# A change to a kernel

A Trainium2 kernel in raw Bass. Each change is traced through the code before it is run; then its result is given, and at the end why.

## The inputs

From the reference program:

~~~python
D_MODEL = 1024
BATCH = 1
SEQ = 1024
DEPTH = 2
DEC_BATCH = 8
DEC_SEQ = 4
PAST_LEN = 4096
PAGE_SIZE = 128
N_MIXERS = 2
N_ATTN_LAYERS = (DEPTH + 1) // 2
N_MLSTM_LAYERS = DEPTH // 2
N_META = 16
EPS = 1e-6
ATT_HEADS = 16
ATT_KV_HEADS = 4
ATT_GROUP = ATT_HEADS // ATT_KV_HEADS
ATT_HEAD_DIM = D_MODEL // ATT_HEADS
WINDOW = 128
ATT_BLOCK = 128
NUM_BUCKETS = 32
MAX_DISTANCE = 128
ML_HEADS = 4
ML_DK = (D_MODEL // 2) // ML_HEADS
ML_DV = D_MODEL // ML_HEADS
ML_CHUNK = 64
GATE_SOFTCAP = 15.0
D_FF = 4 * D_MODEL
kernel_name = "hybrid_swa_sink_mlstm_decoder_step"
~~~

The reference program's inputs, by name, type and shape:

~~~text
x_prompt: float32 [1, 1024, 1024]
x_sample: float32 [8, 4, 1024]
cache_k: float32 [1, 8, 128, 4, 64]
cache_v: float32 [1, 8, 128, 4, 64]
state_C: float32 [1, 8, 4, 128, 256]
state_n: float32 [1, 8, 4, 128]
state_m: float32 [1, 8, 4]
meta_tokens: float32 [16, 1024]
rel_table: float32 [32, 16]
norm_mix: float32 [2, 1024]
norm_mlp: float32 [2, 1024]
attn_w_qkv: float32 [1, 1024, 1536]
attn_q_norm: float32 [1, 64]
attn_k_norm: float32 [1, 64]
attn_sinks: float32 [1, 16]
attn_w_o: float32 [1, 1024, 1024]
mlstm_w_in: float32 [1, 1024, 3072]
mlstm_w_gate: float32 [1, 1024, 8]
mlstm_b_gate: float32 [1, 8]
mlstm_out_norm: float32 [1, 1024]
mlstm_w_out: float32 [1, 1024, 1024]
mlp_w_up: float32 [2, 1024, 4096]
mlp_w_down: float32 [2, 4096, 1024]
~~~

## The kernel

This version passes the check below. Parts that the changes do not touch are left out, as marked.

~~~python
from contextlib import ExitStack
import numpy as np
import concourse.bass as bass
from concourse import mybir
F32 = mybir.dt.float32
F32R = mybir.dt.float32r
ACT = mybir.ActivationFunctionType
ALU = mybir.AluOpType
AX = mybir.AxisListType.X
P = 128
D = 1024
KC = D // P
SEQ, META, NB, NS = 1024, 16, 8, 4
SAMPLE = NB * NS
BLK = 128
NBLK = SEQ // BLK
# ... lines 17 to 22 left out
TILES = NBLK + 1
LAST = SAMPLE + META
EPS = 1e-6
QH, KH, HD, WIN = 16, 4, 64, 128
# ... lines 27 to 122 left out
def build(nc, a, out, scratch):
    with ExitStack() as ctx:
        R0 = 16512
        R1 = R0 + 37024
# ... lines 127 to 129 left out
        WHI = RAW + 16384
        WLO = WHI + 16384
        R4 = WLO + 16384
        BUF = 4320
        R5 = R4 + 2 * BUF + 1088
# ... lines 135 to 139 left out
        def at(name, offset, shape, dt=F32):
            return nc.alloc_sbuf_tensor_at(name, shape, dt, offset=offset)
# ... lines 142 to 173 left out
        bias = at("bias", R0 + 8608 + 9216, [P, QH, 2 * BLK])
# ... lines 175 to 182 left out
        sinks = at("sinks", at_c + 160, [P, QH])
        nsinks = at("nsinks", at_c + 224, [P, QH])
# ... lines 185 to 199 left out
        def sem(name):
            return ctx.enter_context(nc.semaphore(name))
# ... lines 202 to 208 left out
        out_ready = sem("out_ready")
        out_free = sem("out_free")
# ... lines 211 to 215 left out
        qk_sum, qk_ln, qk_rstd, qk_normed = sem("qk_sum"), sem("qk_ln"), sem("qk_rstd"), sem("qk_normed")
# ... lines 217 to 253 left out
        V_LAST = 11
# ... lines 255 to 307 left out
        def norm_hi_act(act, m, f, x, h_hi):
            t = norm_cols(m)
            nc.scalar.activation(h_hi[:, f, t], x[:, f, t], ACT.Copy,
                                 scale=gains[:, gain_of[m], f:f + 1]).then_inc(norm_hi, 1)
# ... lines 312 to 383 left out
        def norm_rstd_act(act, m):
            r, w = (rstd1(), TG1) if m == 3 else (rstd[:, :, :], TG)
            acc_hi_act(act, m)
            for g in range(3):
                act.wait_ge(norm_summed, 3 * m + g + 1)
                nc.scalar.activation(r[:, g, :], ps[:, norm_bank(m, g), 0:w], ACT.Ln, scale=1.0 / D,
                                     bias=eps[:, 0:1]).then_inc(norm_ln, 1)
            act.wait_ge(norm_ln, 3 * m + 3)
            nc.scalar.activation(r, r, ACT.Exp, scale=-0.5).then_inc(norm_rstd, 1)
        def times_rstd(dst, n, scale=1.0, rows=slice(0, P), w=TG):
# ... lines 394 to 591 left out
        def first_units_dve(dve):
# ... lines 593 to 619 left out
            dve.wait_ge(out_ready, 2)
# ... lines 621 to 661 left out
        def v_edge_pool(pool, half):
            if half:
                pool.wait_ge(vt_ready, 3)
                pool.wait_ge(out_free, V_LAST + 1)
            else:
                pool.wait_ge(out_free, 1)
# ... lines 668 to 676 left out
        def qkv_side_pe(pe, u, g):
# ... lines 678 to 683 left out
            if u >= V_UNITS:
# ... lines 685 to 687 left out
                nc.tensor.matmul(o, head_ones_r[:, :], hsq_lo[:, g * TG:g * TG + TG], start=False, stop=True
                                 ).then_inc(qk_sum, 1)
            else:
                pe.wait_ge(out_free, u + 1)
# ... lines 692 to 703 left out
        def qkv_side_act(act, u, groups=range(3)):
            for g in groups:
                s = 3 * (u - V_UNITS) + g
                act.wait_ge(qk_sum, s + 1)
# ... lines 708 to 711 left out
                nc.scalar.activation(head_rstd[:, g, :], ps[:, side_bank(3 * u + g), 0:TG], ACT.Ln,
                                     scale=1.0 / HD, bias=eps[:, 0:1]).then_inc(qk_ln, 1)
# ... lines 714 to 716 left out
        def qkv_act(act):
            for u in range(1, 12):
# ... lines 719 to 726 left out
                if V_UNITS <= u < V_LAST:
                    act.wait_ge(out_free, u + 1)
                    if u > V_UNITS:
                        act.wait_ge(qk_sum, 3 * (u - V_UNITS))
# ... lines 731 to 755 left out
        def qkv_dve(dve):
            for u in range(2, 12):
# ... lines 758 to 763 left out
                dve.wait_ge(out_ready, u + 1)
                if u == V_LAST:
                    dve.wait_ge(qk_normed, 3 * (V_LAST - V_UNITS))
# ... lines 767 to 802 left out
        def v_cross(sp, gp):
            if gp == 0:
                sp.wait_ge(v_taken, 3)
                sp.wait_ge(t_done, 2)
# ... lines 807 to 829 left out
        line = at("line", R0 + 35232, [QH, LINE])
        s_bias = at("s_bias", R1, [P, WIN + NS])
# ... lines 832 to 838 left out
        def head_of(step, k):
            return 8 * (step // 2) + 4 * (k % 2) + 2 * (step % 2) + k // 2
# ... lines 841 to 846 left out
        def bias_read(sp):
# ... lines 848 to 850 left out
            for p0 in range(0, P, COPIES):
                c0, e0, e_src = (0, 3 * HD, 0) if p0 < HD else (HD, 0, 3 * HD)
                for to, src, w in ((c0, c0, 3 * HD), (e0, e_src, HD)):
                    sp.dma_start(bias[p0:p0 + COPIES, :, to:to + w],
                                 line_src(BLK - 1 - p0 + src, [[LINE - 1, COPIES], [BLK * LINE, QH], [1, w]])
                                 ).then_inc(att_in, 16)
        NG = 4 * TILES
        P_BUFS = 4
# ... lines 859 to 878 stand in the diff
        def p_buf(n):
# ... lines 880 to 896 stand in the diff
            return 4 * step + 2 * (k % 2) + k // 2
        def main_at(k):
            return HD * (k % 2)
        def edge_at(k):
            return BLK * (1 - k % 2)
        def scores_of(n, k):
            return ps[:, 2 * (n % 2) + k % 2, 2 * BLK * (k // 2):2 * BLK * (k // 2) + SEEN]
        def bias_of(n, step, k):
            h = head_of(step, k)
            if n % TILES == 0:
                return bias[0:META, h, BLK:BLK + META]
            return bias[:, h, 0:SEEN] if k % 2 else bias[:, h, HD:HD + SEEN]
        def block_of(n):
            step, b = divmod(n, TILES)
            return (COL_M, META, step, b) if b == 0 else (BLK * (b - 1), BLK, step, b)
# ... lines 912 to 914 left out
        def att_block_scores_pe(n):
            qc, nq, step, b = block_of(n)
            gp, ip = divmod(step, 2)
            for i in range(2):
                for half, par, to, kc, w in ((0, 1, 0, -BLK, SEEN), (1, 0, 0, -HD, SEEN), (1, 1, HD, -HD, BLK),
                                             (0, 0, 0, -HD, BLK), (1, 1, 0, HD, HD), (0, 0, BLK, -BLK, HD)):
                    rows, qs = slice(HD * par, HD * par + HD), slice(HD * half, HD * half + HD)
                    last = nc.tensor.matmul(scores_of(n, 2 * i + par)[qs, to:to + w],
                                            q[rows, 4 * gp + 2 * ip + i, qc:qc + BLK][:, qs],
                                            kn[rows, gp, qc + kc:qc + kc + w], start=True, stop=True)
            return last
        def att_scores_pe(pe, n):
            qc, nq, step, b = block_of(n)
            gp, ip = divmod(step, 2)
            if n == 1:
                pe.wait_ge(pool_made, 4)
            if n >= 2:
                pe.wait_ge(s_taken, n - 1)
            if b >= 2:
                att_block_scores_pe(n).then_inc(s_done, 1)
                return
            for k in range(4):
                rows = slice(HD * (k % 2), HD * (k % 2) + HD)
                lhsT = q[rows, 4 * gp + 2 * ip + k // 2, qc:qc + nq]
                if b == 0:
                    last = nc.tensor.matmul(scores_of(n, k)[0:nq, 0:nq], lhsT, kn[rows, gp, qc:qc + nq],
# ... lines 941 to 943 left out
                if b == 1:
                    nc.tensor.matmul(o[:, 0:HD - META], ones[rows, :], unseen[rows, 0:HD - META], start=True, stop=True)
                    nc.tensor.matmul(o[:, HD - META:HD], lhsT, kn[rows, gp, COL_M:COL_M + META], start=True, stop=True)
                    nc.tensor.matmul(o[:, HD:BLK], lhsT, kn[rows, gp, qc:qc + HD], start=True, stop=True)
            if b:
                for half, kc in enumerate((qc - BLK, qc + HD)):
                    for k in range(4):
# ... lines 951 to 955 left out
                        else:
                            last = nc.tensor.matmul(o, q[rows, 4 * gp + 2 * ip + k // 2, qc:qc + BLK][:, qs],
                                                    kn[rows, gp, kc:kc + HD], start=True, stop=True)
            last.then_inc(s_done, 1)
        def att_transpose_pe(pe, n):
            qc, nq, step, b = block_of(n)
            pe.wait_ge(prob_ready, n + 1)
            if n >= 1:
                pe.wait_ge(pT_ready, n)
            for k in range(4):
                pr = prob_of(n, k)
                if b:
                    pr = pr[:, main_at(k):main_at(k) + BLK]
                last = nc.tensor.transpose(ps[0:nq, 4, BLK * k:BLK * k + nq], pr, ident[0:nq, 0:nq])
            if n == 1:
# ... lines 971 to 977 stand in the diff
            qc, nq, step, b = block_of(n)
            gp, ip = divmod(step, 2)
            if n >= 2:
                pe.wait_ge(o_taken, n - 1)
            turns_pe(pe, n)
            if n == 0:
                pe.wait_ge(vmeta_done, 1)
            if n == 2 * TILES:
# ... lines 986 to 992 left out
        def att_own_values_pe(n):
            qc, nq, step, b = block_of(n)
            gp = step // 2
# ... lines 996 to 1002 left out
        def att_edge_values_pe(n):
            qc, nq, step, b = block_of(n)
            gp = step // 2
            o, edge = outs_of(n), probT_of(n)[:, 4 * BLK:6 * BLK].rearrange("p (i s) -> p i s", i=2)
            if b == 0:
                own = probT_of(n)[0:nq, 0:4 * BLK].rearrange("p (k s) -> p k s", k=4)
                for par in range(2):
                    cols = slice((2 * gp + par) * HD, (2 * gp + par) * HD + HD)
                    last = nc.tensor.matmul(o[HD * par:HD * par + HD, :, 0:nq], v_meta[:, cols], own[:, par:4:2, 0:nq],
# ... lines 1012 to 1030 left out
        def att_first_pe(pe, i):
            if i == 0:
                pe.wait_ge(out_free, V_LAST)
# ... lines 1034 to 1045 left out
        def att_pe(pe):
            for n in range(2, NG + 6, 2):
                if 6 <= n < NG + LAG:
                    att_transpose_pe(pe, n - 4)
                if n == NG:
                    turn_k_pe(pe, 0)
                    turn_k_pe(pe, 1)
                if n == NG + 2:
                    sample_scores_pe(pe)
                if n < NG:
# ... lines 1056 to 1062 left out
                if 6 <= n < NG + LAG:
                    att_transpose_pe(pe, n - 3)
                if n >= 4:
                    att_pair_values_pe(pe, [j for j in (n - 5, n - 4) if 0 <= j < NG])
                if n == NG:
                    turn_k_pe(pe, 2)
                    turn_k_pe(pe, 3)
        def att_softmax_dve(dve, n):
            qc, nq, step, b = block_of(n)
            b3 = p_buf(n)
            st = stat[0:nq, b3, :, :]
            dve.wait_ge(s_done, n + 1)
            if n >= P_BUFS:
                dve.wait_ge(t_done, n - P_BUFS + 1)
            if n == 2:
                dve.wait_ge(qk_sum, 30)
            if n == P_BUFS:
                dve.wait_ge(out_ready, V_LAST + 1)
            if n == P_BUFS + 1:
                dve.wait_ge(out_free, V_LAST + 1)
            w = SEEN if b else META
            for k in range(4):
                last = nc.vector.tensor_tensor_reduce(
                    out=prob_of(n, k), in0=scores_of(n, k)[0:nq, 0:w], in1=bias_of(n, step, k), scale=-1.0,
# ... lines 1087 to 1127 stand in the diff
            qc, nq, step, b = block_of(n)
            act.wait_ge(t_done, n + 1)
            if n >= 3:
                act.wait_ge(pv_done, n - 2)
            if b:
                src, dst = ps[:, 4:6, :].rearrange("p b s -> p (b s)")[:, 0:6 * BLK], probT_of(n)
            else:
                src = ps[0:nq, 4, :].rearrange("p (k s) -> p k s", k=4)[:, :, 0:nq]
                dst = probT_of(n)[0:nq, 0:4 * BLK].rearrange("p (k s) -> p k s", k=4)[:, :, 0:nq]
            nc.scalar.activation(dst, src, ACT.Copy).then_inc(pT_ready, 1)
        def o_views(n):
            qc, nq, step, b = block_of(n)
            gp, ip = divmod(step, 2)
            c = 4 * gp + 2 * ip
            src = ps[:, 6 + n % 2, 0:2 * BLK].rearrange("p (i s) -> p i s", i=2)[:, :, 0:nq]
            return src, o_hi[:, c:c + 2, qc:qc + nq], o_lo[:, c:c + 2, qc:qc + nq]
        def att_o_dve(dve, n):
# ... lines 1145 to 1149 left out
            nc.vector.tensor_tensor(lo, src, hi.bitcast(F32), ALU.subtract).then_inc(o_taken, 1)
        def att_first_act(act):
            qkv_side_act(act, V_LAST - 1, (0,))
            att_exp_act(act, 0)
            qkv_side_act(act, V_LAST - 1, (1,))
            att_exp_act(act, 1)
            qkv_side_act(act, V_LAST - 1, (2,))
        def att_act(act):
            for n in range(READY + 1, NG + LAG):
                if n == 3:
                    att_pT_act(act, 0)
                    att_exp_act(act, 2)
# ... lines 1162 to 1165 left out
                if 3 < n <= NG:
                    att_exp_act(act, n - 1)
                if n == NG + 1:
# ... lines 1169 to 1224 left out
        def sample_loads(sp):
            sp.wait_ge(out_ready, 12)
# ... lines 1227 to 1233 left out
        def clear_spread_pool(pool):
            pool.wait_ge(out_ready, 12)
            nc.gpsimd.memset(q_big[:, :, :, :], 0.0).then_inc(q_spread, 1)
        def spread_dve(dve, g):
            if g == 0:
                dve.wait_ge(out_ready, 12)
# ... lines 1240 to 1247 left out
        def turn_k_pe(pe, j):
            if j == 0:
                pe.wait_ge(kc_in, 64)
                pe.wait_ge(s_taken, NG - 1)
# ... lines 1252 to 1266 left out
        def sample_bias_pool(pool, part):
            if part == 0:
                pool.wait_ge(kc_in, 64)
                pool.wait_ge(s_taken, 2 * TILES)
# ... lines 1271 to 1282 left out
        def sample_scores_pe(pe):
            pe.wait_ge(s_taken, NG)
# ... lines 1285 to 1296 left out
        def sample_softmax_dve(dve):
# ... lines 1298 to 1300 left out
            for t in range(4):
                nc.vector.tensor_tensor_reduce(
                    out=s_prob[:, t, :], in0=sc[:, t, :], in1=sb_new[:, t, :], scale=-1.0, scalar=s_sink[:, 1:2],
                    op0=ALU.add, op1=ALU.min, accum_out=s_stat[:, 1, t:t + 1]).then_inc(ss_dve, 1)
# ... lines 1305 to 1307 left out
        def sample_exp_act(act):
            act.wait_ge(ss_dve, 5)
            for t in range(4):
                nc.scalar.activation(s_prob[:, t, :], s_prob[:, t, :], ACT.Exp, scale=-1.0, bias=s_stat[:, 1, t:t + 1],
                                     accum_out=s_stat[:, 3, t:t + 1])
            nc.scalar.activation(s_stat[:, 4, :], s_stat[:, 2, :], ACT.Exp).then_inc(ss_exp, 1)
        def sample_scale_dve(dve):
            dve.wait_ge(ss_exp, 1)
            nc.vector.tensor_tensor(s_stat[:, 3, :], s_stat[:, 3, :], s_stat[:, 4, :], ALU.add).then_inc(ss_dve, 1)
# ... lines 1317 to 1367 left out
        def add_x_dve(dve, n, f, x, m):
            dve.wait_ge(out_ready, n + 1)
            view, w = (grp1, TG1) if m == 3 else (grp, TG)
            nc.vector.tensor_tensor(view(x[:, f, :]), view(x[:, f, :]), ps[:, out_banks(n):out_banks(n) + 3, 0:w],
                                    ALU.add).then_inc(out_free, 1)
        x_back = x_in[0:KC]
        def reload_x(sp):
            sp.wait_ge(s_taken, NG)
# ... lines 1376 to 1392 left out
        def wo_pe(pe):
            pe.wait_ge(w_lo_ready, U_WO + 1)
            pe.wait_ge(o_taken, NG - TILES + 4)
            group_pe(pe, U_WO, N_WO, 0, o_hi, o_lo, TG)
            pe.wait_ge(o_taken, NG - TILES + 7)
            group_pe(pe, U_WO, N_WO, 1, o_hi, o_lo, TG)
            pe.wait_ge(o_taken, NG)
# ... lines 1400 to 1406 left out
            group_pe(pe, U_WO, N_WO, 2, o_hi, o_lo, TG).then_inc(out_ready, 1)
            group_pe(pe, U_WO + 1, N_WO + 1, 2, o_hi, o_lo, TG).then_inc(out_ready, 1)
            for c in range(2, KC):
                pe_unit(pe, U_WO + c, N_WO + c, o_hi, o_lo, taken=o_lo_read if c == KC - 1 else None)
        def project_act(act, u0, n0, m, x, h_hi):
            for c in range(KC):
                split_hi_static(act, u0 + c + AHEAD)
                act.wait_ge(out_free, n0 + c + 1)
                norm_act(act, m, c, x, h_hi)
        def project_dve(dve, u0, n0, m, x, h_hi, h_lo):
            for c in range(KC):
                split_lo_static(dve, u0 + c + AHEAD)
                if c >= 2:
                    norm_acc_dve(dve, m, c - 1)
                if c == KC - 1:
                    first_norm_lo_dve(dve, m, x, h_hi, h_lo, o_lo_read, 1)
                dve.wait_ge(x_back[c], 32)
# ... lines 1424 to 1430 stand in the diff
        def since(name, layer, count):
            return count + (SHARED.get(name, NG) + layer * PER_LAYER[name])
        def mlp_cols(layer):
            return (slice(0, T), TG, grp) if layer == 0 else (slice(0, COL_M), TG1, grp1)
        def half_cols(layer):
            return (T if layer == 0 else COL_M) // 2
        def mlp_rstd(layer):
            return rstd[:, :, :] if layer == 0 else rstd1()
# ... lines 1439 to 1475 left out
        def mlp_slice_sp(sp, layer, i, entry):
# ... lines 1477 to 1485 left out
            else:
                sp.wait_ge(ring_lo_ready, since("ring_lo_ready", layer, i * EVENTS + (E_M0 + NPROD - EVENTS)))
            load_unit(2, 2 * P)
            if not entry:
                sp.wait_ge(ring_lo_ready, since("ring_lo_ready", layer, i * EVENTS))
            load_unit(3, 3 * P)
            sp.wait_ge(ring_lo_ready, since("ring_lo_ready", layer, i * EVENTS + (E_J2 + 1)))
            load_unit(0, 4 * P)
            sp.wait_ge(ring_lo_ready, since("ring_lo_ready", layer, i * EVENTS + (E_J3 + 1)))
            load_pair(0)
            sp.wait_ge(ring_lo_ready, since("ring_lo_ready", layer, i * EVENTS + (E_J0 + 1)))
            load_pair(1)
            sp.wait_ge(ring_lo_ready, since("ring_lo_ready", layer, i * EVENTS + (E_M0 + M_OF["P3", 0] + 1)))
            load_pair(2)
            sp.wait_ge(ring_lo_ready, since("ring_lo_ready", layer, i * EVENTS + (E_M0 + M_OF["P3", 1] + 1)))
            load_pair(3)
            sp.wait_ge(ring_lo_ready, since("ring_lo_ready", layer, i * EVENTS + (E_M0 + M_OF["P3", 2] + 1)))
            load_unit(1, 5 * P)
        def mlp_sp(sp, layer, u0):
# ... lines 1505 to 1513 left out
            sp.wait_ge(ring_lo_ready, since("ring_lo_ready", layer, i * EVENTS - 1))
            sp.dma_start(raw_unit8(2), up[:, :, 512 * i + 256:512 * i + 384]).then_inc(ring_in[0], 16)
            sp.wait_ge(ring_lo_ready, since("ring_lo_ready", layer, i * EVENTS))
            sp.dma_start(raw_unit8(3), up[:, :, 512 * i + 384:512 * i + 512]).then_inc(ring_in[1], 16)
            sp.wait_ge(prod, since("prod", layer, STRASSEN * NPROD))
# ... lines 1519 to 1537 left out
        def prod_hi(act, layer, i, m):
# ... lines 1539 to 1544 left out
            if m < 3:
                act.wait_ge(up_ready, since("up_ready", layer, i * 4 + 3))
            elif m < 7:
                act.wait_ge(up_ready, since("up_ready", layer, i * 4 + 4))
            elif m < RING:
                act.wait_ge(up_ready, since("up_ready", layer, i * 4 + 5))
            else:
                act.wait_ge(prod, since("prod", layer, i * NPROD + (m - RING + 1)))
            nc.scalar.activation(ring_prod(m)[0], raw_block(p, kh, fh), ACT.Copy).then_inc(ring_hi_ready, 1)
        def prod_lo(dve, layer, i, m):
# ... lines 1555 to 1558 left out
            nc.vector.tensor_tensor(lo, raw_block(p, kh, fh), hi.bitcast(F32), ALU.subtract
                                    ).then_inc(ring_lo_ready, 1)
        def weight_sum_pool(pool, layer, i, p, n):
# ... lines 1562 to 1567 left out
            elif n == 1:
                pool.wait_ge(ring_lo_ready, since("ring_lo_ready", layer, split_of("P7")))
                nc.gpsimd.tensor_tensor(a21, a22, a21, ALU.subtract).then_inc(w_sum, 1)
            elif n == 2:
                pool.wait_ge(ring_lo_ready, since("ring_lo_ready", layer, split_of("P1")))
                pool.wait_ge(w_sum, since("w_sum", layer, i * 16 + (4 * p + 2)))
                nc.gpsimd.tensor_tensor(a11, a11, a21, ALU.add).then_inc(w_sum, 1)
            else:
                pool.wait_ge(ring_lo_ready, since("ring_lo_ready", layer, split_of("P2")))
# ... lines 1577 to 1584 left out
        def factor_hi(act, layer, i, idx, f, entry):
            if f in T_OF:
                act.wait_ge(t_made, since("t_made", layer, i * 8 + (4 * idx + T_OF[f] + 1)))
            elif f == 0:
                act.wait_ge(act_sqd, since("act_sqd", layer, i * 4 + (2 * idx + 1)))
                if idx == 0 and not entry:
                    act.wait_ge(prod, since("prod", layer, i * NPROD))
# ... lines 1592 to 1595 left out
        def factor_lo(dve, layer, i, idx, f):
            h = half_cols(layer)
            dve.wait_ge(fac_hi, since("fac_hi", layer, i * NFAC + (FAC_OF[idx, f] + 1)))
            nc.vector.tensor_tensor(f_lo[:, f, idx, 0:h], factor_src(layer, f), f_hi[:, f, idx, 0:h].bitcast(F32),
                                    ALU.subtract).then_inc(fac_lo, 1)
        def t_pool(pool, layer, i, idx, n):
# ... lines 1602 to 1604 left out
            if n == 0:
                pool.wait_ge(fac_lo, since("fac_lo", layer, split_of(0)))
# ... lines 1607 to 1611 left out
            elif n == 2:
                pool.wait_ge(fac_lo, since("fac_lo", layer, split_of(1)))
                nc.gpsimd.tensor_tensor(a1, b2, a1, ALU.subtract).then_inc(t_made, 1)
            else:
                pool.wait_ge(fac_lo, since("fac_lo", layer, split_of(2)))
# ... lines 1617 to 1636 left out
        def square_act(act, layer, i, j):
            t = mlp_cols(layer)[0]
            act.wait_ge(up_taken, since("up_taken", layer, i * 4 + (j + 1)))
            nc.scalar.activation(act_sq[j % 2][:, t], act_sq[j % 2][:, t], ACT.Square).then_inc(act_sqd, 1)
        def relu_dve(dve, layer, i, j, split=None):
            _, w, view = mlp_cols(layer)
            b = up_banks(layer, j)
            dve.wait_ge(up_ready, since("up_ready", layer, i * 4 + (j + 1)))
            if split is not None:
                dve.wait_ge(fac_lo, since("fac_lo", layer, split))
            nc.vector.scalar_tensor_tensor(out=view(act_sq[j % 2][:, :]), in0=ps[:, b:b + 3, 0:w], scalar=0.0,
                                           in1=mlp_rstd(layer), op0=ALU.max, op1=ALU.mult
                                           ).then_inc(up_taken, 1)
        def add_dve(dve, layer, i, m, x):
# ... lines 1651 to 1655 left out
            dve.wait_ge(prod, since("prod", layer, i * NPROD + (m + 1)))
            if before:
                dve.wait_ge(added, since("added", layer, i * NPROD + (before[-1] + 1)))
            o = x[:, 2 * p + fh, h * th:h * th + h].rearrange("p (g n) -> p g n", g=2)
            nc.vector.tensor_tensor(o, o, ps[:, b:b + 2, 0:h // 2], ALU.add).then_inc(added, 1)
        def mlp_slice_act(act, layer, i, entry):
            if entry:
                act.wait_ge(up_ready, since("up_ready", layer, 1))
            else:
                act.wait_ge(prod, since("prod", layer, i * NPROD - (NPROD - 25)))
# ... lines 1666 to 1671 left out
            act.wait_ge(up_ready, since("up_ready", layer, i * 4 + 2))
# ... lines 1673 to 1765 left out
        def mlp_dve(dve, layer, u0, n0, x, prefetch, norm=None, takes=None, units=8):
# ... lines 1767 to 1774 left out
            for j in range(4):
                sq_of = act_sq[0]
                if j:
# ... lines 1778 to 1780 left out
                    dve.wait_ge(up_taken, since("up_taken", layer, 4 * i + j + 1))
# ... lines 1782 to 1791 left out
            for j in range(4, units):
                if j < prefetch:
                    split_down_lo(dve, u0 + j + AHEAD)
                for o in (2 * j - 8, 2 * j - 7):
                    n = n0 + o
                    dve.wait_ge(out_ready, n + 1)
                    nc.vector.tensor_tensor(view(x[:, o, :]), view(x[:, o, :]),
                                            ps[:, out_banks(n):out_banks(n) + 3, 0:w], ALU.add
                                            ).then_inc(out_free, 1)
# ... lines 1801 to 1812 left out
        def first_up_pe(pe, layer, u0, n0, h_hi, h_lo):
# ... lines 1814 to 1816 left out
            pe.wait_ge(out_free, n0 - 1)
# ... lines 1818 to 1826 left out
            last.then_inc(up_ready, 1)
# ... lines 1828 to 1838 left out
        def up_pe(pe, layer, j, hi, lo, weights, between=None):
# ... lines 1840 to 1845 left out
            last.then_inc(up_ready, 1)
        def ring_weights(j):
            return lambda k: ring_w(UNIT_SLOTS[j % 4][k // 2], k % 2)
        def product_pe(pe, layer, i, m):
# ... lines 1850 to 1853 left out
            pe.wait_ge(ring_lo_ready, since("ring_lo_ready", layer, i * EVENTS + (E_M0 + m + 1)))
            if earlier in M_OF:
                pe.wait_ge(added, since("added", layer, i * NPROD + (M_OF[earlier] + 1)))
            if m < 7:
                pe.wait_ge(fac_lo, since("fac_lo", layer, i * NFAC + (FAC_OF[1, f] + 1)))
            if m == 0:
                pe.wait_ge(up_taken, since("up_taken", layer, i * 4 + 4))
            elif name == "P2" and p == 0:
                pe.wait_ge(up_taken, since("up_taken", layer, i * 4 + 5))
# ... lines 1863 to 1866 left out
            last.then_inc(prod, 1)
        def last_product_pe(pe, layer, i):
            product_pe(pe, layer, i, NPROD - 1)
        def mlp_slice_pe(pe, layer, u0, n0, i, hi, lo, entry):
            if entry:
                pe.wait_ge(w_lo_ready, u0 + 2)
                pe.wait_ge(out_free, n0)
# ... lines 1874 to 1876 left out
                pe.wait_ge(up_taken, since("up_taken", layer, 1))
            else:
                pe.wait_ge(ring_lo_ready, since("ring_lo_ready", layer, i * EVENTS))
                pe.wait_ge(added, since("added", layer, i * NPROD + (M_OF["P2", PAIRS - 1] + 1 - NPROD)))
                up_pe(pe, layer, 1, hi, lo, ring_weights(1), lambda: last_product_pe(pe, layer, i - 1))
                pe.wait_ge(added, since("added", layer, i * NPROD))
            pe.wait_ge(ring_lo_ready, since("ring_lo_ready", layer, i * EVENTS + (E_J2 + 1)))
            up_pe(pe, layer, 2, hi, lo, ring_weights(2))
            pe.wait_ge(ring_lo_ready, since("ring_lo_ready", layer, i * EVENTS + (E_J3 + 1)))
            pe.wait_ge(up_taken, since("up_taken", layer, i * 4 + 2))
            up_pe(pe, layer, 3, hi, lo, ring_weights(3))
            pe.wait_ge(ring_lo_ready, since("ring_lo_ready", layer, i * EVENTS + (E_J0 + 1)))
            pe.wait_ge(up_taken, since("up_taken", layer, i * 4 + 3))
# ... lines 1890 to 1892 left out
        def mlp_pe(pe, layer, u0, n0, hi, lo, turns=None, units=8):
# ... lines 1894 to 1898 left out
            pe.wait_ge(ring_lo_ready, since("ring_lo_ready", layer, i * EVENTS))
            pe.wait_ge(added, since("added", layer, i * NPROD + (M_OF["P2", PAIRS - 1] + 1 - NPROD)))
            up_pe(pe, layer, 1, hi, lo, ring_weights(1), lambda: last_product_pe(pe, layer, i - 1))
            pe.wait_ge(added, since("added", layer, i * NPROD))
# ... lines 1903 to 1905 left out
            pe.wait_ge(up_taken, since("up_taken", layer, 4 * i + 2))
            up_pe(pe, layer, 3, hi, lo, ring_weights(3))
            downs_pe(pe, layer, u0, n0, turns, units)
        def downs_pe(pe, layer, u0, n0, turns, units):
            _, w, _ = mlp_cols(layer)
            ups = 4 * layer
            for j in range(4, units):
                pe.wait_ge(w_lo_ready, u0 + j + 1)
                slot = (u0 + j) % 4
                for c in range(2):
                    o = 2 * (j - 4) + c
                    if o < 2:
                        pe.wait_ge(up_taken, since("up_taken", layer, 4 * STRASSEN + 3 + o))
                    else:
                        pe.wait_ge(out_free, n0 + o - 1)
# ... lines 1921 to 1936 left out
                    last.then_inc(out_ready, 1)
# ... lines 1938 to 1981 left out
        n_rows = at("n_rows", R0 + 34368 + 1024, [NB * MH + MH, P])
        n_cols = at("n_cols", R0 + 34368 + 1536, [P, NB * MH + MH])
# ... lines 1984 to 2014 left out
             "bc_free", "kT_ready", "st_ready", "dm_ready", "decay_ready", "sw_ready", "kts_ready", "qs_ready",
             "num_ready", "dd_step", "sq_ready", "z_ready", "ln_z", "r_ready", "ytok_ready", "yT_ready", "y_ready",
             "yhi_ready", "ylo_ready", "cup_ready", "c_new"))
        (s_in, s_mm, s_masked, s_decay, s_prep, s_n0, qz_ready, c0_in, s_num, s_sq, s_max, s_z, s_ln, s_r, s_y,
         s_turned, s_gated, s_hi, s_lo) = (sem(s) for s in (
             "s_in", "s_mm", "s_masked", "s_decay", "s_prep", "s_n0", "qz_ready", "c0_in", "s_num", "s_sq", "s_max",
             "s_z", "s_ln", "s_r", "s_y", "s_turned", "s_gated", "s_hi", "s_lo"))
        sm_kb, sm_cup, sm_c, sm_n, n_t, n_out, c_out = (sem(s) for s in (
# ... lines 2023 to 2029 stand in the diff
            pool.dma_start(scratch["x1"], x[:, :, :]).then_inc(x1_saved, 16)
            pool.wait_ge(x1_saved, 16)
            pool.wait_ge(norm_lo, part_base(3))
            pool.wait_ge(norm_sq, sq_base(3))
            pool.wait_ge(out_ready, N_IN + 1)
            pool.dma_start(keep[:, :], a["keep"]).then_inc(keep_in, 16)
            pool.dma_start(m0[:, :], a["state_m"][0].rearrange("b h -> h b"),
                           allow_slow_non_contiguous=True).then_inc(keep_in, 16)
        def gates_pe(pe):
            n = N_IN
            pe.wait_ge(wg_gained, 1)
            for k in range(KC):
                pe.wait_ge(out_free, n if k == KC - 1 else n - 1)
# ... lines 2043 to 2045 left out
            last.then_inc(out_ready, 1)
# ... lines 2047 to 2049 left out
        def gates_act1(act):
            act.wait_ge(gate_dve, 1)
            act.wait_ge(out_free, N_IN + 1)
            nc.scalar.activation(t_if[:, :], t_if[:, :], ACT.Tanh, scale=1.0 / CAP, bias=bg15[:, 0:1]
# ... lines 2054 to 2056 left out
            nc.scalar.activation(t_f[:, :], t_f[:, :], ACT.Exp, scale=-CAP).then_inc(gate_act, 1)
            act.wait_ge(gate_act, 2)
            nc.scalar.activation(t_f[:, :], t_f[:, :], ACT.Ln, bias=1.0).then_inc(gate_act, 1)
        def gates_dve(dve):
            dve.wait_ge(out_ready, N_IN + 1)
# ... lines 2062 to 2070 left out
            last.then_inc(out_free, 1)
        def gates_dve2(dve):
            step = [1]
            def do(ins):
                step[0] += 1
                ins.then_inc(gate_dve, 1)
                dve.wait_ge(gate_dve, step[0])
# ... lines 2078 to 2110 left out
        def gates_act2(act):
            act.wait_ge(gate_dve, GATE_STEPS)
            nc.scalar.activation(rows_m[64:64 + MH, 0:T], m_prev[:, 0:T], ACT.Exp)
            nc.scalar.activation(rows_m[96:96 + MH, 0:T], m_abs[:, 0:T], ACT.Exp, scale=-1.0).then_inc(gate_act, 1)
# ... lines 2115 to 2129 left out
        def mlast_load(sp):
            sp.wait_ge(rows_out, 64)
            sp.wait_ge(out_ready, N_IN + 1)
            sp.dma_start(mlast[SAMPLE:LAST, :].unsqueeze(2), line_src(T - 1, [[0, META], [TP, MH], [1, 1]]),
                         allow_slow_non_contiguous=True).then_inc(mlast_in, 16)
        def s_loads(sp):
            sp.wait_ge(rows_out, 64)
            sp.wait_ge(out_ready, N_IN + 1)
# ... lines 2138 to 2148 left out
        def bc_load(pool, c):
            if c == 1:
                pool.wait_ge(out_ready, N_OUT - 1)
            elif c == 2:
                pool.wait_ge(og_out, 16 * (KC - 1))
            elif c == 4:
                pool.wait_ge(out_ready, N_OUT)
# ... lines 2156 to 2161 left out
        def cols_load(sp, tiles):
            sp.wait_ge(rows_out, 64)
            sp.wait_ge(out_ready, N_IN + 1)
# ... lines 2165 to 2172 left out
        def in_side_pe(pe, vc, g):
# ... lines 2174 to 2178 left out
            pe.wait_ge(out_free, N_IN + 1 + 8 + vc + 1)
# ... lines 2180 to 2187 left out
        def s_prep_pe(pe):
            pe.wait_ge(out_free, N_IN + 1 + 8)
# ... lines 2190 to 2202 left out
        def s_mask_dve(dve):
            dve.wait_ge(s_in, 16 * 5)
            nc.vector.tensor_tensor(sc[:, 1:2], sc[:, 1:2], sc[:, 1:2], ALU.mult)
            nc.vector.tensor_tensor(dec_s[:, :], dec_s[:, :], own_causal, ALU.add).then_inc(s_masked, 1)
        def s_decay_act(act):
            act.wait_ge(s_masked, 1)
            nc.scalar.activation(dec_s[:, :], dec_s[:, :], ACT.Exp, bias=sc[:, 0:1]).then_inc(s_decay, 1)
        def s_prep_dve(dve):
# ... lines 2211 to 2214 left out
            dve.wait_ge(sk_step, SK_STEP + 1)
            nc.vector.tensor_tensor_reduce(out=k_f_junk[:, :], in0=dec_s[:, NS - 1:SAMPLE:NS], in1=own_batch[:, :],
                                           scale=1.0, scalar=0.0, op0=ALU.mult, op1=ALU.add,
                                           accum_out=k_weight[:, 0:1]).then_inc(sk_step, 1)
            dve.wait_ge(sk_step, SK_STEP + 2)
# ... lines 2220 to 2247 left out
        def in_act(act):
            for c in range(24):
# ... lines 2250 to 2260 left out
                if c >= 16:
                    act.wait_ge(out_free, N_IN + c + 2)
# ... lines 2263 to 2402 left out
        def qs_pool(pool, c):
# ... lines 2404 to 2408 left out
            qc = qk[:, 0:MH, BLK * (c - 1):BLK * c]
# ... lines 2410 to 2518 left out
        def wk0_act(act):
            act.wait_ge(cols_in, 16 * TILES)
            act.wait_ge(mlast_in, 16)
            for h in range(MH):
                last = nc.scalar.activation(wk0[SAMPLE:LAST, h:h + 1], mlast[SAMPLE:LAST, h:h + 1], ACT.Exp,
                                            bias=colv[SAMPLE:LAST, NBLK, h:h + 1])
# ... lines 2525 to 2533 left out
        def squares_act(act, c):
# ... lines 2535 to 2537 left out
            for i, h in enumerate(heads_of(c)):
                act.wait_ge(num_ready, 4 * (c - 1) + i + 1)
                nc.scalar.activation(y_tok[:, h, :], ps[:, h, 0:DV], ACT.Square, scale=DV ** -0.5,
                                     accum_out=yst[:, 2, h:h + 1])
# ... lines 2542 to 2743 left out
        def out_dve(dve):
# ... lines 2745 to 2758 left out
            dve.wait_ge(out_ready, N_OUT + KC)
            last_norm_lo_dve(dve, 3, x2, h_hi2, h_lo2)
        NORM3_AT = ((), (), (0,), (1,), (2,), (3, 4), (5,), (6,), (7,))
        def out_act(act):
            for c in range(KC + 1):
                if c < KC:
                    split_hi_static(act, U_OUT + c + AHEAD)
                for f in NORM3_AT[c]:
                    act.wait_ge(out_free, N_OUT + f + 1)
                    if f == 0:
                        act.wait_ge(sk_lo, SK_LO + 3)
# ... lines 2770 to 2804 left out
        def y_turn_pe(pe, i):
# ... lines 2806 to 2811 left out
            elif i < Y_PAIR:
                t = i - Y_HALF
                if t == 0:
                    pe.wait_ge(out_free, Y_OUTS - 2)
# ... lines 2816 to 2818 left out
            else:
                if i == Y_PAIR:
                    pe.wait_ge(out_free, Y_OUTS)
# ... lines 2822 to 2830 left out
        def tokens_pe(pe):
            pe.wait_ge(w_lo_ready, U_END)
            slot = (U_END - 1) % 4
            for d, t in enumerate(Y_TOKENS):
                pe.wait_ge(out_free, Y_OUTS - 1 if d < 3 else Y_OUTS + d - 2)
# ... lines 2836 to 2842 left out
                last.then_inc(out_ready, 1)
# ... lines 2844 to 2884 left out
        def tokens_dve(dve):
            dve.wait_ge(y_act, 5)
            for d, t in enumerate(Y_TOKENS):
                rows = slice(0, P) if t < NBLK else slice(P - SAMPLE, P)
                o = y_st[rows, t, 768:D]
                dve.wait_ge(out_ready, Y_OUTS + d + 1)
                nc.vector.tensor_tensor(o, o, ps[rows, token_bank(d), 0:256], ALU.add).then_inc(out_free, 1)
# ... lines 2892 to 2899 left out
        def y_store(sp):
# ... lines 2901 to 2905 left out
            for d, t in enumerate(Y_TOKENS):
# ... lines 2907 to 2909 left out
                sp.wait_ge(out_free, Y_OUTS + d + 1)
# ... lines 2911 to 2972 left out
            y_store(sp)
        @block.gpsimd
        def _(pool):
            nc.gpsimd.memset(rel_ext[BUCKETS:BUCKETS + 1, :], 1.0).then_inc(pool_made, 1)
            pool.wait_ge(pool_made, 1)
            nc.gpsimd.memset(diag[:, NBLK * P:TP], 0.0).then_inc(pool_made, 1)
            bias_pool(pool)
            diag_pool(pool)
# ... lines 2981 to 2992 stand in the diff
                    clear_spread_pool(pool)
                if n == 3:
                    v_edge_pool(pool, 1)
                if BUILD_AT <= n < BUILD_AT + 2 + NB:
                    sample_bias_pool(pool, n - BUILD_AT)
            mlp_pool(pool, 0)
            gates_pool(pool)
            f_rows_pool(pool)
# ... lines 3001 to 3096 left out
~~~

## The check

Each version is built for the chip and then run in the instruction-level simulator with its race detector on. The run must end, and the outputs must be finite and agree with the reference within bounds. A version can fail by a data race, a semaphore race, a deadlock, NaN or inf, wrong values, a read of memory that it has not written, or a refusal by the build. The simulator fills memory that was never written with NaN and refuses most reads of bytes that still belong to an earlier tile.

## Change 1, to the kernel above

~~~diff
--- before.py
+++ after.py
@@ -859,20 +859,20 @@
         LAG, READY = 4, 2
         SPREAD_AT, BUILD_AT = NG // 2, NG // 2 + 4
         SEEN = BLK + HD
-        prob = [at(f"prob{i}", (R4, R4 + 4096, R5, R1 + 29216)[i], [P, 4 * SEEN]) for i in range(P_BUFS)]
+        ROW, ROW_M = SEEN + 1, META + 1
+        prob = [at(f"prob{i}", (R4, R4 + 4096, R5, R1 + 29216)[i], [P, 4 * ROW]) for i in range(P_BUFS)]
         probT = [at(f"probT{i}", o, [P, 6 * BLK]) for i, o in enumerate(
             (WHI + 4096 * (10 % 4), WHI + 4096 * (11 % 4), WLO + 4096 * (11 % 4)))]
-        prob_m = at("prob_m", R0 + 36768, [META, 4, META])
-        prob_1 = at("prob_1", WLO + 4096 * (10 % 4), [P, 4 * SEEN])
+        prob_m = at("prob_m", R0 + 35488, [META, 4, ROW_M])
+        prob_1 = at("prob_1", WLO + 4096 * (10 % 4), [P, 4 * ROW])
         v_nat = at("v_nat", WLO + 4096 * (10 % 4), [P, 2, NBLK, HD])
         unseen = at("unseen", R0 + 35232, [P, HD])
         at_s = at_c + 352 + 2048
         stat = at("stat", at_s, [P, P_BUFS, 5, 4])
-        esink = at("esink", at_s + 320, [P, P_BUFS, 4])
         o_hi = at("o_hi", R3, [P, KC, TP], F32R)
         o_lo = at("o_lo", R2, [P, KC, TP], F32R)
         s_done, s_taken = sem("s_done"), sem("s_taken")
-        logit_done, exp_done = sem("logit_done"), sem("exp_done")
+        sink_set, exp_done = sem("sink_set"), sem("exp_done")
         den_done, rden_done, prob_ready = sem("den_done"), sem("rden_done"), sem("prob_ready")
         t_done, pT_ready, pv_done = sem("t_done"), sem("pT_ready"), sem("pv_done")
         o_hi_done, o_taken, vmeta_done = sem("o_hi_done"), sem("o_taken"), sem("vmeta_done")
@@ -880,17 +880,20 @@
             return (3, 2, 0, 1)[n % P_BUFS]
         def prob_all(n):
             return prob_1 if n == 1 else prob[p_buf(n)]
-        def prob_of(n, k):
-            if n % TILES == 0:
-                return (prob_m if n == 0 else prob[p_buf(n)][0:META, 0:4 * META].rearrange("p (k s) -> p k s", k=4)
-                        )[:, k, :]
-            return prob_all(n)[:, SEEN * k:SEEN * k + SEEN]
         def probs_of(n):
             if n == 0:
                 return prob_m[:, :, :]
             if n % TILES == 0:
-                return prob[p_buf(n)][0:META, 0:4 * META].rearrange("p (k s) -> p k s", k=4)
+                return prob[p_buf(n)][0:META, 0:4 * ROW_M].rearrange("p (k s) -> p k s", k=4)
             return prob_all(n)[:, :].rearrange("p (k s) -> p k s", k=4)
+        def row_of(n, k):
+            return probs_of(n)[:, k, :]
+        def prob_of(n, k):
+            at_0 = 1 - k % 2
+            return row_of(n, k)[:, at_0:at_0 + (SEEN if n % TILES else META)]
+        def sinks_of(n):
+            w = ROW if n % TILES else ROW_M
+            return probs_of(n).rearrange("p (i a) s -> p i (a s)", i=2)[:, :, 0:2 * w:2 * w - 1]
         def probT_of(n):
             return probT[n % 3][:, :]
         def sink_at(step, k):
@@ -971,7 +974,7 @@
                 pe.wait_ge(out_free, V_LAST + 1)
             if b:
                 for i in range(2):
-                    e = 2 * SEEN * i + BLK
+                    e = 2 * ROW * i + 1 + BLK
                     last = nc.tensor.transpose(ps[:, 5, BLK * i:BLK * i + BLK], prob_all(n)[:, e:e + BLK], ident)
             last.then_inc(t_done, 1)
         def att_values_ready_pe(pe, n):
@@ -1087,41 +1090,43 @@
                     scalar=nsinks[0:nq, sink_at(step, k):sink_at(step, k) + 1], op0=ALU.add, op1=ALU.min,
                     accum_out=st[:, 1, k:k + 1])
             last.then_inc(s_taken, 1)
-        def att_logit_pool(pool, n):
+        def att_sink_pool(pool, n):
+            qc, nq, step, b = block_of(n)
+            if n == 0:
+                pool.wait_ge(out_free, 1)
+            elif n == 1:
+                pool.wait_ge(out_ready, V_LAST)
+            elif n == 2:
+                pool.wait_ge(qk_sum, 30)
+            elif n == P_BUFS:
+                pool.wait_ge(out_ready, V_LAST + 1)
+            elif n == P_BUFS + 1:
+                pool.wait_ge(out_free, V_LAST + 1)
+            if n >= P_BUFS:
+                pool.wait_ge(t_done, n - P_BUFS + 1)
+            nc.gpsimd.tensor_copy(sinks_of(n), nsinks[0:nq, 4 * step:4 * step + 4].rearrange("p (a i) -> p i a", a=2)
+                                  ).then_inc(sink_set, 1)
+        def att_exp_act(act, n):
             qc, nq, step, b = block_of(n)
             st = stat[0:nq, p_buf(n), :, :]
-            pool.wait_ge(s_taken, n + 1)
-            logit, least = (st[:, j, :].rearrange("p (i a) -> p i a", i=2) for j in (2, 1))
-            nc.gpsimd.tensor_tensor(logit, sinks[0:nq, 4 * step:4 * step + 4].rearrange("p (a i) -> p i a", a=2), least, ALU.add
-                                    ).then_inc(logit_done, 1)
-        def att_exp_act(act, n):
-            qc, nq, step, b = block_of(n)
-            b3 = p_buf(n)
-            st = stat[0:nq, b3, :, :]
             act.wait_ge(s_taken, n + 1)
+            act.wait_ge(sink_set, n + 1)
             for k in range(4):
-                pr = prob_of(n, k)
-                nc.scalar.activation(pr, pr, ACT.Exp, scale=-1.0, bias=st[:, 1, k:k + 1],
-                                     accum_out=st[:, 3, k:k + 1])
-            act.wait_ge(logit_done, n + 1)
-            nc.scalar.activation(esink[0:nq, b3, :], st[:, 2, :], ACT.Exp).then_inc(exp_done, 1)
-        def att_den_pool(pool, n):
-            nq = block_of(n)[1]
-            b3 = p_buf(n)
-            st = stat[0:nq, b3, :, :]
-            pool.wait_ge(exp_done, n + 1)
-            nc.gpsimd.tensor_tensor(st[:, 3, :], st[:, 3, :], esink[0:nq, b3, :], ALU.add).then_inc(den_done, 1)
+                pr = row_of(n, k)
+                last = nc.scalar.activation(pr, pr, ACT.Exp, scale=-1.0, bias=st[:, 1, k:k + 1],
+                                            accum_out=st[:, 3, k:k + 1])
+            last.then_inc(exp_done, 1)
         def att_den_dve(dve, n):
             nq = block_of(n)[1]
             st = stat[0:nq, p_buf(n), :, :]
-            dve.wait_ge(den_done, n + 1)
+            dve.wait_ge(exp_done, n + 1)
             nc.vector.reciprocal(st[:, 4, :], st[:, 3, :]).then_inc(rden_done, 1)
         def att_scale_pool(pool, n):
             qc, nq, step, b = block_of(n)
             b3 = p_buf(n)
             pool.wait_ge(rden_done, n + 1)
             pr = probs_of(n)
-            w = SEEN if b else META
+            w = ROW if b else ROW_M
             nc.gpsimd.tensor_tensor(pr, pr, stat[0:nq, b3, 4, :].unsqueeze(2).to_broadcast([nq, 4, w]),
                                     ALU.mult).then_inc(prob_ready, 1)
         def att_pT_act(act, n):
@@ -1424,7 +1429,7 @@
                 add_x_dve(dve, n0 + c, c, x, m)
             dve.wait_ge(out_ready, n0 + KC)
             last_norm_lo_dve(dve, m, x, h_hi, h_lo)
-        up_ready, prod, up_taken, added, fac_lo, ring_lo_ready = s_done, t_done, s_taken, o_taken, logit_done, rden_done
+        up_ready, prod, up_taken, added, fac_lo, ring_lo_ready = s_done, t_done, s_taken, o_taken, sink_set, rden_done
         act_sqd, fac_hi, ring_hi_ready, t_made, w_sum = exp_done, pT_ready, qk_rstd, prob_ready, sb_built
         ring_in = [kc_in, att_in]
         SHARED = {"ring_hi_ready": 3 * (V_LAST - V_UNITS), "w_sum": 2 + NB, "ring_in0": 64, "ring_in1": 16 * 16 + 64}
@@ -2023,7 +2028,7 @@
             "sm_kb", "sm_cup", "sm_c", "sm_n", "n_t", "n_out", "c_out"))
         c0_out = [sem(f"c0_out{i}") for i in range(4)]
         sk_step, sk_out, sk_in, sk_hi, sk_lo = den_done, line_out, const_in, ss_exp, ss_dve
-        SK_STEP, SK_OUT, SK_HI, SK_LO = NG, 16, 1, 8
+        SK_STEP, SK_OUT, SK_HI, SK_LO = 0, 16, 1, 8
         x2_in = x_in[0:KC]
         def gates_pool(pool):
             pool.wait_ge(out_free, N_IN)
@@ -2981,12 +2986,10 @@
             v_edge_pool(pool, 0)
             unseen_pool(pool)
             for n in range(NG + 1):
-                if n:
-                    att_den_pool(pool, n - 1)
                 if n == 2:
                     att_scale_pool(pool, 1)
                 if n < NG:
-                    att_logit_pool(pool, n)
+                    att_sink_pool(pool, n)
                 if n and n != 2:
                     att_scale_pool(pool, n - 1)
                 if n == 2:
~~~

### Trace

Step 1. The hunks in order.
- Layout: prob rows grow from 192 to ROW=193 floats. `prob_m` moves from R0+36768 to R0+35488 with ROW_M=17. `esink` goes. `logit_done` becomes `sink_set`.
- Views: `probs_of`, new `row_of`, `prob_of`, `sinks_of`.
- Edge transpose offset: `e = 2 * ROW * i + 1 + BLK`.
- Pool: `att_logit_pool` and `att_den_pool` go, `att_sink_pool` arrives. ACT runs Exp over the whole row. DVE waits on `exp_done`. The scale width is ROW or ROW_M.
- Aliases: `fac_lo` becomes `sink_set`; SK_STEP goes from NG to 0.
- Pool loop: order of sink and scale.

Step 2. Row layout. For even k, `at_0 = 1`: scores fill columns 1..192 and column 0 is free. For odd k, `at_0 = 0`: scores fill 0..191 and column 192 is free. `sinks_of` views a pair as 386 elements and slices `0:2*w:2*w-1`, giving indices 0 and 385. These are the two free columns. For w=17 the indices are 0 and 33. Every element of a row has one writer.

Step 3. Sink order. The source `(a i) -> i a` takes element 2a+i for k=2i+a. The index function returns `4 * step + 2 * (k % 2) + k // 2`, which is the same. Both sides are [nq,2,2] in SBUF, legal for GpSimd.

Step 4. Values. Exp computes exp(-x + least). With x = nsinks this is exp(sink + least), which the old code formed from `sinks` plus `least`. `accum_out` over the row includes it, so st[3] is the full denominator. The scale also multiplies the sink column, which no transpose reads.

Step 5. Transposes. In pair i, the even row's edge is elements 1+128..192 and the odd row starts at 193 with its edge 193..256. The slice from 129 for 128 elements covers exactly those. The main part uses `prob_of` with `main_at` 0 or 64, relative to the scores. For b=0 the view is 16 wide. All match.

Step 6. Space. A prob buffer is 4*193*4 = 3088 bytes, 16 more than before. R4+3088 stays below R4+4096, and R4+4096+3088 = R4+7184 stays below R5 = R4+9728. `prob_1` fits its 4096-byte slot. The 16 bytes past R5+3072 and R1+32288 have neighbours in left-out lines; this stays open.

Step 7. Does the new `prob_m` hit live data? It covers R0+35488..35760. `unseen` ends at 35232+256 = 35488, so it is clear. `line` starts at 35232 on the same 16 partitions and its LINE floats very likely cover these bytes. DVE's softmax(0) writes here and reads `bias` in the same instruction. `bias` comes from DMAs whose DRAM source holds the stored line, so a correctly ordered bias read lies behind the line's store. The pool's sink(0) follows `unseen_pool`, which already overwrites the start of `line`. The waits inside `unseen_pool` are left out. The later `n_rows` and `n_cols` belong to the mLSTM phase, after n=0 is consumed.

Step 8. First use of each buffer by the pool.
- n=0: `out_free` 1. The writer of `nsinks` is not printed, so its ordering cannot be confirmed.
- n=1: `prob_1` is lo slot 10%4=2, read by unit 10; `out_ready` 11 says those matmuls are complete.
- n=2: `qk_sum` 30, the wait DVE uses for R4. Could DVE still read something there that the pool does not know of? If group 2's rstd lay there and DVE had consumed it first, DVE's own wait on 30 would be redundant; its presence suggests PE operands only. n=3 inherits this.
- n=4: `out_ready` 12 for R1+29216. n=5: `out_free` 12 for R5. Both equal DVE's waits.

Step 9. Reuse. From n=4, `t_done >= n-3` means the transposes of n-4 are complete, and the pool's own scale of n-4 precedes them. Middle trip n=18: the wait is 15, for tile 14, and `p_buf(14) = p_buf(18) = 0`. Last, n=35: wait 32, tile 31. ACT's Exp waits `s_taken` n+1 and `sink_set` n+1, so both writers are ordered before it. The pool and DVE may write one buffer at once, but at disjoint elements. A detector working by bounding ranges would object; nothing printed says that it does.

Step 10. Is there a cycle? Pool trips: sink0; sink1, scale0; scale1, sink2; sink3, scale2; sink4, scale3. Exp(0) needs sink0 and exp(1) needs sink1, which needs only `out_ready` 11. `qk_sum` 30 is awaited after scale1, so transposes 0 and 1 are not blocked by it. Sink4's `out_ready` 12 is already needed by softmax(4). That gates scores(6) through `s_taken` 5, and the order of PE trip 6 places transpose 3 late (`n - 3` after the score block); PE issues unit 11 before that trip, so unit 11 does not wait for scale3. In steady state sink(n) needs transpose n-4, as softmax(n) does, and that needs scale n-4, issued earlier on the pool. Exp(n) gains no dependency that closes a loop.

Step 11. Removed waits. The pool lost `s_taken` n+1, `exp_done` and `den_done`. Scale(n) waits `rden_done`, behind DVE's reciprocal, behind `exp_done`, behind `s_taken`. `clear_spread_pool` and `sample_bias_pool` keep explicit waits (`out_ready` 12, `kc_in` 64, `s_taken` 18). At the end, scale(35) carries all softmaxes. DVE's reciprocal reads st[3], all four accumulators of which precede the increment on the last Exp; the Trainium skill's PSUM page says that ScalarE's queue is strict FIFO, and the increment fires on completion.

Step 12. Counts. `sink_set` gets 36 increments, one per tile, matching the NG default that `since("fac_lo", ...)` uses. Exp(35) has observed 36, so DVE's later increments are ordered after it. `exp_done` is still 36. `den_done` gets none before sk_step, so SK_STEP=0 is right and the waits become +1, +2. No printed use of `logit_done` or `esink` remains.

Step 13. Weighing. Arithmetic, views, counts and the wait graph all close. Open points are the writer of `nsinks` against `out_free` 1, the 16 extra bytes at two buffers, and the overlay of `prob_m` on `line`. The riskiest new access is the pool's early write of the sink columns into a buffer still in use; `pool.wait_ge(t_done, n - P_BUFS + 1)` and the first-use waits close it. The forecast is a pass.

Verdict before the run: it passes the check (chance of passing: 74 in 100).

### Result

The version passed the check. It also gave the right result on a Trainium2 chip.

## Why change 1 passed

A near version read memory that it had not written, or went out of bounds:

~~~text
RuntimeError: Attempt to read data for sbuf tensor w_lo_60 (id: 17) accessed memory that's potentially conflicting with
  - prob_1_113 (line 141, 
~~~

From that version to this one:

~~~diff
--- before.py
+++ after.py
@@ -1095,4 +1095,12 @@
             if n == 0:
                 pool.wait_ge(out_free, 1)
+            elif n == 1:
+                pool.wait_ge(out_ready, V_LAST)
+            elif n == 2:
+                pool.wait_ge(qk_sum, 30)
+            elif n == P_BUFS:
+                pool.wait_ge(out_ready, V_LAST + 1)
+            elif n == P_BUFS + 1:
+                pool.wait_ge(out_free, V_LAST + 1)
             if n >= P_BUFS:
                 pool.wait_ge(t_done, n - P_BUFS + 1)
~~~

The place most exposed is the Pool's new early write. The old kernel's Pool touched a tile's statistics only after `s_taken` n+1. `att_sink_pool` writes sink columns into the probability buffer itself and does not wait for that tile's softmax. For n=1 the buffer is `prob_1` at `WLO + 4096 * (10 % 4)`, the bytes of low weight slot 2. `pool.wait_ge(out_ready, V_LAST)` waits for 11 finished units, so unit 10 has read its low weights first.

The near version lacks that line. There, sink(1) had behind it only the queue's earlier waits, such as `out_free` 1. Its message names a read of `w_lo_60` against `prob_1_113`, which is this pair: the weight slot was claimed by the sink copy before its last weight reader. The near version also lacks the waits for n=2, `P_BUFS` and `P_BUFS + 1`; its run stopped at `prob_1`, so their individual need is not run.

The softmax of tile 1 has its own protection: it waits for `s_done`, from PE work likely issued after the unit's matmuls. From n=4 on, `t_done` n-3 protects reuse. The deciding rule comes from the code and the message: a new first writer of overlaid bytes must be ordered after their last reader.

The trace in hindsight. The forecast was right, and step 8 decided it: `prob_1` is slot 10%4=2, and `out_ready` 11 releases it. Step 11 is false in "The pool lost `s_taken` n+1, `exp_done` and `den_done`": the Pool waited on `s_taken` and `exp_done` only; it incremented `den_done`, and DVE waited on it. Step 1's "order of sink and scale" is also false: the hunk drops `att_den_pool` and renames a call; the scale's place is unchanged. Step 8's reading of `qk_sum` 30 ("its presence suggests PE operands only") was a guess. Steps 6, 7 and 8 left the extra 16 bytes, `line` and the writer of `nsinks` to left-out lines; the pass shows no fault there in the simulator, and the chip run gave right results.

To carry over. When a change lets another engine write part of an overlaid buffer before the former first writer, find the last reader of those bytes for each buffer's first use, and check that the new writer is ordered after it, by its own wait or through a chain of waits.
